# A change to a kernel

A Trainium2 kernel in raw Bass. Each change is traced through the code before it is run; then its result is given, and at the end why.

## The inputs

From the reference program:

~~~python
D_MODEL = 1024
BATCH = 1
SEQ = 512
DEPTH = 1
CHUNK = 64
HEAD_DIM = 64
RWKV_HEADS = 8
D_RWKV = RWKV_HEADS * HEAD_DIM
DECAY_LORA = 64
ICLR_LORA = 64
DECAY_SCALE = 0.606531
GN_EPS = 64e-5
ATT_HEADS = 8
D_ATT = ATT_HEADS * HEAD_DIM
IDX_HEADS = 8
IDX_DIM = 64
TOPK_MAX = 256
Q_BLOCK = 128
NORM_EPS = 1e-6
N_RWKV_COLS = 3 * D_RWKV + DECAY_LORA + ICLR_LORA + D_RWKV
N_DSA_COLS = 3 * D_ATT + D_ATT + IDX_HEADS * IDX_DIM + IDX_DIM + IDX_HEADS
N_MERGE_COLS = 2 * D_MODEL
N_IN = N_RWKV_COLS + N_DSA_COLS + N_MERGE_COLS
RWKV_SPLITS = (D_RWKV, 2 * D_RWKV, 3 * D_RWKV, 3 * D_RWKV + DECAY_LORA,
               3 * D_RWKV + DECAY_LORA + ICLR_LORA)
DSA_SPLITS = (D_ATT, 2 * D_ATT, 3 * D_ATT, 4 * D_ATT,
              4 * D_ATT + IDX_HEADS * IDX_DIM,
              4 * D_ATT + IDX_HEADS * IDX_DIM + IDX_DIM)
_first_inputs = first_inputs
_narrow_inputs = first_inputs
GRID_W = 64
CTX_LEN = 256
D_MIX = D_MODEL
CONV_CH = D_MIX // 2
CONV_WIDTH = 31
def setup_inputs(seed=0):
    out = dict(first_inputs(seed))
    for name, value in second_inputs(seed + 1).items():
        if name != "x":
            out[name + "_2"] = value
    for name, value in third_inputs(seed + 2).items():
        if name != "x":
            out[name + "_3"] = value
    return out
def setup_inputs(seed=0):
    import zlib
    import numpy as np
    out = dict(_drawn_inputs(seed))
    spreads = {}
    factors = {'q_gain': 5.89,
     'k_gain': 7.6,
     'b_mod_2': 2.92,
     'norm_mix_g_2': 8.0,
     'conv_b_2': 7.84,
     'conv_ln_g_2': 8.0,
     'conv_ln_b_2': 8.0,
     'rpb_2': 8.0,
     'norm_ffn_g_2': 6.184}
    for name, (base, spread) in spreads.items():
        noise = np.random.default_rng([zlib.crc32(name.encode()), seed]).standard_normal(out[name].shape)
        drawn = base * np.exp(spread * noise) if base else spread * noise
        out[name] = jnp.asarray(drawn.astype(out[name].dtype))
    for name, factor in factors.items():
        out[name] = (out[name] * factor).astype(out[name].dtype)
    return out
~~~

## The kernel

This version passes the check below. Parts that the changes do not touch are left out, as marked.

~~~python
from contextlib import ExitStack, nullcontext
import numpy as np
import concourse.bass as bass
from concourse import mybir
F32 = mybir.dt.float32
ALU = mybir.AluOpType
ACT = mybir.ActivationFunctionType
AXX = mybir.AxisListType.X
MUL, ADD, SUB, MAX, MIN = ALU.mult, ALU.add, ALU.subtract, ALU.max, ALU.min
P = 128
T = 512
D = 1024
KD = D // P
TB = T // P
L = 256
HD = 64
BIG = 1e30
BANKS = 8
RING = 4
# ... lines 20 to 31 left out
        self.sem, self.total, self.base = sem, 0, 0
# ... lines 33 to 35 left out
    def at(self, n):
        return self.base + n
# ... lines 38 to 40 left out
    def __call__(self, ins, sig=None, step=1):
# ... lines 42 to 46 left out
    def after(self, sig, n):
        self.eng.wait_ge(sig.sem, sig.at(n))
# ... lines 49 to 71 left out
    first = np.clip(query - 8, 0, 48)
# ... lines 73 to 90 left out
class Chip:
# ... lines 92 to 108 left out
        self.ps = ctx.enter_context(nc.psum_tensor("ps", [P, BANKS, 512], F32))
        self.S = {}
# ... lines 111 to 117 left out
        first = len(block1_plan(arrays) + block2_mixer_plan(arrays))
# ... lines 119 to 134 left out
    def meet(self, eng):
        for sem, n in self.ends:
# ... lines 137 to 140 left out
    def counter(self, name):
        if name not in self.S:
            self.S[name] = Counter(self.ctx.enter_context(self.nc.semaphore(name)))
# ... lines 144 to 146 left out
    def v(self, name, i=0, n=None):
        a, w = AT[name]
        return self.vec[:, a + i:a + i + (n or 1)]
# ... lines 150 to 157 left out
    def slot(self, i, n=1, kt=None):
# ... lines 159 to 165 left out
    def stream(self, sp, upto):
        upto = min(upto, len(self.plan))
        while self.issued < upto:
# ... lines 169 to 172 left out
            sources, kt, c = self.plan[i]
# ... lines 174 to 177 left out
            dst = self.block_view(i)
            for src, c0, n in sources:
                if len(src.shape) == 2:
                    dst = self.slots[self.slot_of[i]][:, 0:kt * c]
                    sp.dma_start(dst, src).then_inc(sig.sem, 16)
                elif src.shape[1] < kt:
                    sp.dma_start(dst[:, c0:c0 + src.shape[1], 0:n], src).then_inc(sig.sem, 16)
                else:
                    sp.dma_start(dst[:, :, c0:c0 + n], src).then_inc(sig.sem, 16)
# ... lines 187 to 192 left out
    def weight_parts(self, i):
        w = self.block_view(i)
# ... lines 195 to 202 left out
    def block_view(self, i):
        _, kt, c = self.plan[i]
        return self.slots[self.slot_of[i]][:, 0:kt * c].rearrange("p (k c) -> p k c", k=kt)
    def block_wait(self, eng, i):
        eng.wait_ge(*self.arrived[i])
def blocks(w, c0, c1):
    kt = w.shape[0] // P
    width = min(SLOT // kt, 512)
    out = []
    for c in range(c0, c1, width):
        n = min(width, c1 - c)
        out.append(([(w[:, c:c + n].rearrange("(k p) c -> p k c", p=P), 0, n)], kt, n))
    return out
def joined(w, parts):
# ... lines 217 to 221 left out
def nothing(*engine):
# ... lines 223 to 231 left out
def weight_sums(ch, i):
    return seq(*[weight_sum(ch, i, n) for n in range(4)])
def activation_sum(ch, n, source=None):
# ... lines 235 to 239 left out
def activation_sums(ch, source=None):
    return seq(*[activation_sum(ch, n, source) for n in range(4)])
PRODUCTS = (1, 6, 7, 5, 3, 4, 2)
PLAIN_FIRST = (1, 2, 6, 7, 5, 3, 4)
def seven_tiles(ch, tiles, b, natural, dst, before=None, plain_first=False):
# ... lines 245 to 247 left out
    def first(a, act, ps, sig):
        if before:
            before(a)
        a(act.copy(d11, ps.rearrange("p (m t) -> p m t", m=2)), None if plain_first else sig)
        if plain_first:
            a(act.copy(d12, ps.rearrange("p (m t) -> p m t", m=2)), sig)
    def add(*steps, after_copy=False):
        def part(v, dve, ps, sig):
            if after_copy:
                v.after(by_act, copied)
            for out, x, op in steps:
                got = ps.rearrange("p (m t) -> p m t", m=2)
                v(dve.tensor_tensor(out, x, got, op), sig if out is steps[-1][0] else None)
        return part
# ... lines 262 to 268 left out
def seven_into_stream(ch, tiles, b, n, source, room, gains=None):
# ... lines 270 to 274 left out
    def first(a, act, ps, sig):
        a(act.copy(u, taken(ps)), sig)
# ... lines 277 to 300 left out
STREAM_DONE = [2, 3, 0, 1, 6, 7, 4, 5]
def norm_beside_seven(norm, beside, summed=True):
# ... lines 303 to 309 left out
    beside.add(5, scalar=squares(6, norm.square(0), norm.square(1)), vector=None)
    beside.add(6, scalar=squares(7, norm.square(2), norm.square(3)), vector=norm.gather(1))
    beside.add(7, vector=seq(norm.gather(2), norm.gather(3)))
    beside.add(12, scalar=squares(13, norm.square(4), norm.square(5), norm.square_quarter(0)))
    beside.add(12, vector=seq(norm.gather(4), norm.gather(5)))
# ... lines 315 to 324 left out
def project(ch, nblocks, tiles, ahead=None, extra_sync=None, vector_first=None, vector_after=None, scalar_after=None,
            banks=BANKS, tensor_beside={}, vector_beside={}, scalar_beside={}, norm=None, normed_from=0, order=None, split=None,
            joined=None, early=None):
    nc = ch.nc
    first = ch.used
    R = banks
    order = order or list(range(R))
    if ahead is None:
        ahead = RING3 if first >= ch.third_block else RING
# ... lines 334 to 337 left out
    def shape(t):
        b, kind, where, src, ntok, _ = t
        c = ch.plan[first + b][2] if b is not None else P
        if kind == "T":
            return min(P, c - where), ntok
        if kind == "N":
            return P, c
        if isinstance(kind, tuple):
            return P, T if kind[0] == "W" else kind[2] - kind[1]
# ... lines 347 to 350 left out
    meet = nothing if joined else ch.meet
    with nullcontext(ch.block) as block:
        @block.sync
        def _(sp):
            meet(sp)
            if extra_sync:
                extra_sync(sp)
            ch.stream(sp, first + nblocks + ahead)
        @block.tensor
        def _(pe):
            last = -1
            if joined:
                pe.wait_ge(by_act.sem, by_act.at(0))
                pe.wait_ge(by_dve.sem, by_dve.at(0))
            meet(pe)
            tensor_beside.get(-1, nothing)(pe)
            if split:
                count, half_ready, between = split
                ch.block_wait(pe, first)
                half_ready(pe)
                for n in range(count):
                    _, _, where, src, ntok, _ = tiles[n]
                    for k in range(2):
                        pe.matmul(ch.ps[:, order[n], 0:ntok], ch.block_view(first)[:, k, where:where + P], src[:, k, 0:ntok],
                                  start=k == 0, stop=False)
                    between.get(n, nothing)(pe)
# ... lines 377 to 388 stand in the diff
                i = first + b if b is not None else None
                if b is not None and b != last:
                    ch.block_wait(pe, i)
                    last = b
                if n >= R:
                    if tiles[n - R][5][1] is not None:
                        pe.wait_ge(by_dve.sem, by_dve.at(int(nv[n - R])))
                    else:
                        pe.wait_ge(by_act.sem, by_act.at(int(na[n - R])))
                m, f = shape(t)
                bank = ch.ps[:, order[n % R], :]
                if kind == "X":
                    pe.wait_ge(by_act.sem, by_act.at(int(na[where])))
                    ins = pe.transpose(bank[:, 0:P], src, ch.m("ident"))
                    ins.then_inc(ready.sem, 1)
                    ready.total += 1
                    tensor_beside.get(n, nothing)(pe)
                    continue
                w = ch.block_view(i)
                _, kt, c = ch.plan[i]
                if kind[0] == "W":
                    a_, b_, need_w, need_h = product_operands(ch, i, kind[1], src)
                    if need_w:
                        pe.wait_ge(weight_ready.sem, 4 * ch.sum_order[i] + need_w)
                    if (norm or src is not None) and need_h:
                        pe.wait_ge(h_ready.sem, h_ready.at(need_h))
                    for j in range(2):
                        if j == 1 and n - 0.5 in tensor_beside:
                            tensor_beside[n - 0.5](pe)
                        for k in range(4):
                            if n == normed_from and j == 0 and norm:
                                norm.wait(pe, k)
                            if n == normed_from + 1 and j == 0 and norm and kind[1] == 2:
                                norm.wait(pe, 4 + k)
                            cols = slice(j * P, (j + 1) * P)
                            st, mv = (b_[:, k, cols], a_[:, k, :]) if kind[2] else (a_[:, k, cols], b_[:, k, :])
                            ins = pe.matmul(bank[:, j * L:(j + 1) * L], st, mv, start=k == 0, stop=k == 3)
                elif kind == "M":
                    for k in range(kt):
                        for g in range(4):
# ... lines 429 to 435 stand in the diff
                            norm.wait(pe, k)
                        if k and n - 1 + k / kt in tensor_beside:
                            tensor_beside[n - 1 + k / kt](pe)
                        if kind == "T":
                            ins = pe.matmul(bank[0:m, 0:f], w[:, k, where:where + m], src[:, k, 0:ntok],
                                            start=k == 0, stop=k == kt - 1)
                        else:
                            c0 = kind[1] if isinstance(kind, tuple) else 0
                            ins = pe.matmul(bank[0:m, 0:f], src[:, k, where:where + P], w[:, k, c0:c0 + f],
                                            start=k == 0, stop=k == kt - 1)
                ins.then_inc(ready.sem, 1)
                ready.total += 1
                tensor_beside.get(n, nothing)(pe)
        @block.scalar
        def _(act):
            a = Line(act, ch.S["scalar_step"])
            if joined and ch.vector_end:
                act.wait_ge(*ch.vector_end)
            meet(act)
# ... lines 455 to 458 left out
            scalar_beside.get(-1, nothing)(a, act)
            for n, t in enumerate(tiles):
                if t[5][0] is not None:
                    m, f = shape(t)
                    a.after(ready, n + 1)
                    t[5][0](a, act, ch.ps[0:m, order[n % R], 0:f], by_act)
                scalar_beside.get(n, nothing)(a, act)
# ... lines 466 to 469 left out
        def _(dve):
            v = Line(dve, ch.S["vector_step"])
            if joined and ch.scalar_before:
                dve.wait_ge(*ch.scalar_before)
            meet(dve)
# ... lines 475 to 478 left out
            vector_beside.get(-1, nothing)(v, dve)
            for n, t in enumerate(tiles):
                if t[5][1] is not None:
# ... lines 482 to 485 left out
                    t[5][1](v, dve, ch.ps[0:m, order[n % R], 0:f], by_dve)
                vector_beside.get(n, nothing)(v, dve)
# ... lines 488 to 490 left out
    ch.used = first + nblocks
# ... lines 492 to 497 left out
    dst, bias, first = band
# ... lines 499 to 503 left out
def modulated(ch, tiles, nblocks, bands):
# ... lines 505 to 508 left out
    for kind, i in sorted(place, key=place.get):
        b = place[kind, i]
        if kind == "main":
# ... lines 512 to 524 left out
    dst, bias, first = band
# ... lines 526 to 531 left out
def copy_to(out):
    return (lambda a, act, ps, sig: a(act.copy(out, ps), sig), None)
def act_to(out, func, **kw):
    return (lambda a, act, ps, sig: a(act.activation(out, ps, func, **kw), sig), None)
def inverse_root(a, act, out, src, scale, eps, done):
    a(act.activation(out, src, ACT.Ln, bias=eps, scale=scale))
# ... lines 538 to 542 left out
class Norm:
    def __init__(self, ch, src, dst, ntok, gain, shift, bank, sq, room, tag="", order=None, banded=False):
        self.order, self.banded = order or list(range(src.shape[1])), banded
        self.ch, self.src, self.dst, self.n, self.gain, self.bias = ch, src, dst, ntok, gain, shift
        self.kt, self.bank = src.shape[1], ch.ps[:, bank, 0:ntok]
        self.sq, self.rstd, self.tmp = sq[:, :, 0:ntok], room[:, 0, 0:ntok], room[:, 1:3, 0:ntok]
# ... lines 549 to 552 left out
    def square(self, k):
        def part(a, act):
            if k >= 4:
                a.after(self.gathered, k - 3)
            a(act.square(self.room(k), self.src[:, self.order[k], :]), self.squares)
# ... lines 558 to 563 left out
    def sum(self, pe):
        pe.wait_ge(self.gathered.sem, self.gathered.at(self.kt - 2))
        pe.matmul(self.bank, self.ch.m("ones"), self.room(0), start=True, stop=False)
        pe.wait_ge(self.squares.sem, self.squares.at(self.kt))
        pe.matmul(self.bank, self.ch.m("ones"), self.room(self.kt - 1), start=False, stop=True).then_inc(self.sums.sem, 1)
        self.sums.total += 1
    def square_quarter(self, i):
        n, cols = self.order[6], slice(i * L, (i + 1) * L)
        def part(a, act):
            a(act.square(self.tmp[:, i, :].rearrange("p (m t) -> p m t", m=2), self.src[:, n:n + 2, cols]), self.squares)
# ... lines 574 to 590 left out
    def root(self, a, act):
        a.after(self.sums, 1)
        inverse_root(a, act, self.rstd, self.bank, 1.0 / (P * self.kt), self.ch.eps[:, 0:1], self.rooted)
    def add_shift(self, a, act):
        for k in range(self.kt if self.bias is not None else 0):
# ... lines 596 to 600 left out
    def scale(self, v, dve):
        v.after(self.rooted, 1)
        for k in range(self.kt):
# ... lines 604 to 606 left out
            v(dve.scalar_tensor_tensor(out, self.src[:, k, :], self.gain[k], self.rstd, MUL, MUL), self.scaled)
# ... lines 608 to 610 left out
class ChainedNorm:
    def __init__(self, ch, gain, gain2, sq, order):
        self.ch, self.order, self.kt, self.sq = ch, order, KD, sq
        self.src, self.dst, self.g, self.g2 = ch.xT, ch.hT, gain, gain2
        self.sum_bank, self.turn_bank, self.both_rooms, self.first_room = (ch.ps[:, i, :] for i in (0, 1, 6, 7))
        self.columns, self.both = ch.sm[:, 0:16].rearrange("p (k c) -> p k c", c=2), ch.sm[:, 16:24]
        self.r1, self.t, self.r2, self.half = (ch.sm[:, 168 + 4 * i:172 + 4 * i] for i in range(4))
        self.rows = sq[0:2, 0, :]
# ... lines 619 to 628 left out
    def square(self, k):
        def part(a, act):
            if k >= 4:
                a.after(self.sums, k - 3)
            a(act.square(self.sq[:, k % 4, :], self.src[:, self.order[k], :]), self.squares)
        return part
    def sum(self, k):
        def part(pe):
# ... lines 637 to 639 left out
            pe.matmul(self.sum_bank[0:2, :], self.columns[:, self.order[k], :], self.sq[:, k % 4, :], start=k == 0,
# ... lines 641 to 643 left out
    def copy_sums(self, a, act):
        a.after(self.sums, KD)
        a(act.copy(self.rows, self.sum_bank[0:2, :]), self.copied)
# ... lines 647 to 699 left out
def seq(*parts):
    def run(*engine):
        for part in parts:
            part(*engine)
    return run
class Beside:
    def __init__(self):
        self.tensor, self.scalar, self.vector = {}, {}, {}
    def add(self, where, tensor=None, scalar=None, vector=None):
        place = int(np.floor(where))
        for parts, key, part in ((self.tensor, where, tensor), (self.scalar, place, scalar),
                                 (self.vector, place, vector)):
            if part:
                parts[key] = seq(parts[key], part) if key in parts else part
    def project(self, ch, nblocks, tiles, **options):
        project(ch, nblocks, tiles, tensor_beside=self.tensor, scalar_beside=self.scalar,
                vector_beside=self.vector, **options)
def beside_stream(norm, n0=0):
# ... lines 718 to 723 left out
    kt = norm.kt
# ... lines 725 to 730 left out
def block1_start(ch, block):
    nc, A, ps = ch.nc, ch.A, ch.ps
    got_vec, got_masks, got_rest = ch.counters("vectors_loaded", "masks_loaded", "other_masks_loaded")
    got_x = ch.counters(*[f"x_loaded{i}" for i in range(4)])
    zeroed, conditions, squares, gathered, sums, rooted, rows, staged, turned, ready = ch.counters(
        "conditions_zeroed", "conditions_ready", "norm_squares", "norm_gathered", "norm_sums", "norm_root", "ada_rows",
        "rows_staged", "rows_turned", "h_ready")
# ... lines 738 to 740 left out
        ch.free_at[b] = (rows.sem, rows.at(n + 1))
    @block.sync
    def _(sp):
        def load(dst, src, got):
            sp.dma_start(dst, src).then_inc(got.sem, 16)
# ... lines 746 to 753 left out
    def modulation(pe, n):
        w = ch.block_view(ada[n])
# ... lines 756 to 767 left out
    def _(pe):
# ... lines 769 to 788 left out
    def _(act):
# ... lines 790 to 801 left out
        for n in range(4):
            a.after(rows, n + 1)
            a(act.copy(ch.mstage[:, n, :], ps[:, 4 + n % 2, 0:P]), staged)
    @block.vector
    def _(dve):
# ... lines 807 to 818 left out
        for n, first in enumerate(ADA_ORDER):
# ... lines 820 to 834 left out
def block1_rwkv_projection(ch):
# ... lines 836 to 838 left out
    for dst, first, b in outs:
# ... lines 840 to 858 left out
    at = [woven.index(t) for group in groups for t in group]
    beside = Beside()
    load = rwkv_prepare(ch, beside, at[1:5], at[5:9], at[13:17])
    with nullcontext(ch.block) as block:
        early = block1_start(ch, block)
        beside.project(ch, 16, woven, banks=4, ahead=1, extra_sync=load, joined=block, early=early)
def rwkv_prepare(ch, beside, k_at, r_at, g_at):
    ps = ch.ps
# ... lines 867 to 869 left out
    before, cum, inverse = ch.slot(8), ch.slot(5), ch.slot(10)
    aux = ch.counter("aux_loaded")
    (sq_ready, th_ready, products, lora_out, roots, cum_ready, exps, cml_ready, bonus_in) = ch.counters(
# ... lines 873 to 875 left out
    def load(sp):
        for dst, src in ((wup[0:64, :], ch.A["w_up"]), (wup[64:128, :], ch.A["a_up"])):
            sp.dma_start(dst, src).then_inc(aux.sem, 16)
            aux.total += 16
    def product(pe, *args):
        pe.matmul(*args, start=True, stop=True).then_inc(products.sem, 1)
        products.total += 1
# ... lines 883 to 907 left out
    def sigmoids(first):
        def part(a, act):
            for j in (first, first + 1):
                for i, (out, bias) in enumerate(((before, "w0"), (key, "a0"))):
                    a.after(products, 2 * j + i + 1)
# ... lines 913 to 915 left out
    def key_roots(a, act):
        for j in range(4):
            a.after(products, 9 + j)
# ... lines 919 to 937 left out
    def keys(v, dve):
# ... lines 939 to 956 left out
    def bonus(v, dve):
        for j in range(4):
            v.after(products, 13 + j)
# ... lines 960 to 965 left out
    beside.add(r_at[1], None, None, keys)
# ... lines 967 to 969 left out
    return load
def rwkv_within_chunks(ch):
    nc, ps = ch.nc, ch.ps
    nT, bT = ch.slot(4), ch.slot(6)
    vN, nN = ch.slot(11), ch.rslot(7)
    w1T, w2 = ch.slot(0), ch.slot(1)
    order = [0, 2, 1, 3, 4, 6, 5, 7]
    place = {h: q for q, h in enumerate(order)}
    room = ch.ring.rearrange("p r n -> p (r n)").rearrange("p (i n) -> p i n", n=2048)
# ... lines 979 to 984 stand in the diff
    def group(i, g):
        return room[:, i, g * 512:(g + 1) * 512].rearrange("p (n t) -> p n t", t=64)
    def keys(h, c):
        return slice(64 * (h % 2), 64 * (h % 2) + 64), h // 2, slice(c * 64, (c + 1) * 64)
    def wide(mask):
        return mask.unsqueeze(1).to_broadcast([P, 8, 64])
    plain = [("copy", D2, XD, D_), ("copy", XD2, D_, XD), ("copy", D_, XD2, D2), ("both", None, D2, None),
             ("add", INV, D_, INV), ("copy", D2, XD, D_), ("add", INV, D2, INV), ("copy", XD2, INV, "I"),
             ("copy", D2, XO, XD2), ("add", D_, D2, INV), ("add", D_, D2, D_), ("add", D_, D2, D_),
             ("copy", XD, LK, D_), ("w2", None, XD, "v")]
    with nullcontext(ch.block) as block:
        @block.tensor
        def _(pe):
            n = 0
            ch.meet(pe)
            rows_left = iter(range(16))
            def turn_rows():
# ... lines 1002 to 1006 left out
                for j in range(4):
                    ins = pe.transpose(ps[:, R + i % 2, j * P:(j + 1) * P],
# ... lines 1009 to 1011 left out
            def free(unit):
                if unit >= R:
                    pe.wait_ge(evacuated.sem, evacuated.at(unit - R + 1))
            def ready(ins):
                ins.then_inc(products.sem, 1)
                products.total += 1
            for q in (0, 1, 4, 5):
                free(n + 1)
                for s in range(4):
                    for par in range(2):
                        for e in range(2):
                            rows, j, tok = keys(order[q + 2 * e], 2 * s + par)
                            ins = pe.matmul(ps[64 * par:64 * par + 64, (n + e) % R, s * P:(s + 1) * P], nT[rows, j, tok],
                                            ch.W[rows, 6:8, j * 512 + tok.start:j * 512 + tok.stop], start=True, stop=True)
                            if s == 3 and par == 1:
# ... lines 1027 to 1029 left out
            for g in (0, 2):
                free(n + 1)
                for jj in range(2):
                    for s in range(4):
                        for par in range(2):
                            for e in range(2):
                                rows, j, tok = keys(order[2 * (g + e) + jj], 2 * s + par)
                                ins = pe.matmul(ps[64 * par:64 * par + 64, (n + e) % R,
                                                   (4 * jj + s) * 64:(4 * jj + s + 1) * 64],
                                                bT[rows, j, tok], nT[rows, j, tok], start=True, stop=True)
                                if jj == 1 and s == 3 and par == 1:
# ... lines 1041 to 1045 left out
            for how, _, left, right in plain:
                if how == "w2":
                    pe.wait_ge(copied.sem, copied.at(8))
                for unit in range(8 if how == "both" else 4):
                    g = unit // 2 if how == "both" else unit
                    pe.wait_ge(evacuated.sem, evacuated.at(before[g]))
                    free(n)
                    bank = n % R
                    for q in (unit,) if how == "both" else (2 * unit, 2 * unit + 1):
                        h = order[q]
                        for s in range(4):
                            for par in range(2):
                                rows = slice(64 * par, 64 * par + 64)
# ... lines 1059 to 1061 left out
                                else:
                                    k = 4 * (q % 2) + s
                                    cols = slice(k * 64, (k + 1) * 64)
                                    moving = (ch.half_mask("I")[rows] if right == "I" else
                                              vN[rows, s, h * HD:(h + 1) * HD] if right == "v" else mat(right, par, q, s))
                                ins = pe.matmul(ps[rows, bank, cols], mat(left, par, q, s), moving, start=True, stop=True)
# ... lines 1068 to 1070 left out
                    if unit == 0:
                        turn_rows()
                before = list(after)
            for jp in range(2):
                free(n + 1)
                for jj in range(2):
                    for s in range(4):
                        for e in range(2):
                            for par in range(2):
                                odd = (e + par) % 2
                                h = 2 * (2 * jp + jj) + odd
                                ins = pe.matmul(ps[64 * odd:64 * odd + 64, (n + par) % R,
                                                   (4 * jj + s) * 64:(4 * jj + s + 1) * 64],
                                                nN[64 * par:64 * par + 64, s, h * HD:(h + 1) * HD],
                                                mat(D_, par, place[h], s), start=True, stop=True)
# ... lines 1086 to 1091 stand in the diff
            ch.meet(act)
# ... lines 1093 to 1098 stand in the diff
            v = Line(dve, ch.S["vector_step"])
            n = 0
            ch.meet(dve)
            for q in (0, 2, 1, 3, 4, 6, 5, 7):
                v.after(products, n + 1)
                both = room[:, D_:LK + 1:LK, q * 256:(q + 1) * 256].rearrange("p i (s t) -> p s i t", t=64)
                mask = ch.half_mask("L16", 2).rearrange("p (i t) -> p i t", t=64)
                v(dve.tensor_tensor(both, ps[:, n % R, :].rearrange("p (s i t) -> p s i t", i=2, t=64),
                                    mask.unsqueeze(1).to_broadcast([P, 4, 2, 64]), MUL), evacuated)
                n += 1
            for g in range(4):
                v.after(products, n + 1)
                bank = ps[:, n % R, :].rearrange("p (n t) -> p n t", t=64)
                v(dve.tensor_tensor(group(XD, g), bank, wide(ch.half_mask("U16")), MUL))
                v(dve.tensor_tensor(group(XO, g), bank, wide(ch.half_mask("Uoff")), MUL))
                v(dve.tensor_tensor(group(INV, g), group(XD, g), wide(ch.half_mask("I")), ADD), evacuated)
                n += 1
            for how, out, _, _ in plain:
                for unit in range(8 if how == "both" else 4):
                    v.after(products, n + 1)
                    bank = ps[:, n % R, :].rearrange("p (n t) -> p n t", t=64)
                    if how == "both":
                        pair = ps[:, n % R, :].rearrange("p (s i t) -> p i s t", i=2, t=64)
                        inv, xd = (room[:, i, unit * 256:(unit + 1) * 256].rearrange("p (s t) -> p s t", t=64)
                                   for i in (INV, XD))
                        v(dve.tensor_tensor(inv, pair[:, 1], inv, ADD))
                        v(dve.tensor_copy(xd, pair[:, 0]), evacuated)
                    elif how == "copy":
                        v(dve.tensor_copy(group(out, unit), bank), evacuated)
                    elif how == "add":
                        v(dve.tensor_tensor(group(out, unit), bank, group(INV, unit), ADD), evacuated)
                    else:
                        h = order[2 * unit]
# ... lines 1132 to 1143 stand in the diff
    w1T, u = ch.slot(0), ch.slot(1)
    bN, kN, vN = ch.slot(9), ch.slot(10), ch.slot(11)
    states = [ch.rpiece(c)[:, 0:256].rearrange("p (j v) -> p j v", v=HD) for c in range(8)]
    tmp = ch.rpiece(8)[:, 0:256].rearrange("p (j v) -> p j v", v=HD)
    end = ch.sm[:, 64:96].rearrange("p (j c) -> p j c", c=8)
    u_sum, u_ready, s_sum, s_ready = ch.counters("u_sum", "u_ready", "state_sum", "state_ready")
    v_keys = ch.slot(4)
    def key_values(c):
        def part(pe):
            s, rows = c // 2, slice(64 * (c % 2), 64 * (c % 2) + 64)
            if c >= 2:
                pe.wait_ge(s_ready.sem, s_ready.at(c))
            for j in range(4):
                for e in range(2):
                    cols = slice((2 * j + e) * HD, (2 * j + e + 1) * HD)
                    pe.matmul(ps[64 * e:64 * e + 64, 6 + c % 2, j * HD:(j + 1) * HD], kN[rows, s, cols], vN[rows, s, cols],
                              start=j == 0, stop=False, skip_group_check=True)
        return part
    def read_state(c):
        def part(pe):
            rows = slice(64 * (c % 2), 64 * (c % 2) + 64)
            pe.wait_ge(s_ready.sem, s_ready.at(c + 1))
            for j in range(4):
                for e in range(2):
                    keys = slice(64 * e, 64 * e + 64)
                    ins = pe.matmul(ps[rows, 4 + e, j * HD:(j + 1) * HD], w1T[keys, j, c * 64:(c + 1) * 64], states[c][keys, j, :], start=True, stop=True)
            ins.then_inc(u_sum.sem, 1)
            u_sum.total += 1
        return part
    def write_state(c):
        def part(pe):
            s, rows = c // 2, slice(64 * (c % 2), 64 * (c % 2) + 64)
            if c > 0:
                pe.wait_ge(u_ready.sem, u_ready.at(c))
            for j in range(4):
                for e in range(2):
                    cols = slice((2 * j + e) * HD, (2 * j + e + 1) * HD)
                    ins = pe.matmul(ps[64 * e:64 * e + 64, 6 + c % 2, j * HD:(j + 1) * HD], bN[rows, s, cols],
                                    u[rows, s, cols], start=False, stop=j == 3, skip_group_check=True)
            ins.then_inc(s_sum.sem, 1)
            s_sum.total += 1
        return part
    def update(v, dve):
        v(dve.memset(states[0], 0.0), s_ready)
        for c in range(8):
            s, rows = c // 2, slice(64 * (c % 2), 64 * (c % 2) + 64)
            if c > 0:
                v.after(u_sum, c)
                got = ps[rows, 4:6, 0:256].rearrange("p e (j v) -> p j e v", v=HD)
                part = u[rows, s, :].rearrange("p (j e v) -> p j e v", e=2, v=HD)
                v(dve.tensor_tensor(part, got, part, ADD), u_ready)
            if c < 7:
                v.after(s_sum, c + 1)
                got = ps[:, 6 + c % 2, 0:256].rearrange("p (j v) -> p j v", v=HD)
# ... lines 1198 to 1211 stand in the diff
    u, vN, yT = ch.slot(1), ch.slot(11), ch.slot(2)
    states = [ch.rpiece(c)[:, 0:256].rearrange("p (j v) -> p j v", v=HD) for c in range(8)]
    mb = [ch.rpiece(9 + i).rearrange("p (s t) -> p s t", t=P) for i in range(4)]
    mI = ch.m4("mUI")
    cen, sq = ch.slot(0), [ch.rpiece(9 + i) for i in range(4)]
    q, k = ch.slot(9), ch.slot(10)
    grams, masked, y_sum, y_out, sums, cen_out, sq_out, roots = ch.counters(
        "grams", "grams_masked", "y_sum", "y_out", "y_means", "y_centred", "y_squares", "y_roots")
    B0 = 2
# ... lines 1221 to 1236 left out
    def pair_output(j):
        def part(pe):
# ... lines 1239 to 1242 left out
            for c in range(8):
                for e in range(2):
                    rows = slice(64 * e, 64 * e + 64)
                    pe.matmul(ps[rows, bank, c * 64:(c + 1) * 64], states[c][rows, j, :], rdT[rows, j, c * 64:(c + 1) * 64],
                              start=c == 0, stop=False, skip_group_check=True)
            for s in range(4):
                cols = slice(s * P, (s + 1) * P)
                for i, rows_of in enumerate((u, vN)):
                    for e in range(2):
                        rows, hc = slice(64 * e, 64 * e + 64), slice((2 * j + e) * HD, (2 * j + e + 1) * HD)
# ... lines 1253 to 1278 left out
    def centre(v, dve):
        for j in range(4):
            v.after(sums, j + 1)
            v(dve.scalar_tensor_tensor(cen[:, j, :], ps[:, B0 + j, :], -1.0 / HD, yT[:, j, :], MUL, ADD), cen_out)
# ... lines 1283 to 1290 left out
    def take_output(j):
        def part(a, act):
            a.after(y_sum, j + 1)
            a(act.copy(yT[:, j, :], ps[:, B0 + 4 + j % 2, :]), y_out)
# ... lines 1295 to 1299 left out
    def take_roots(a, act):
        for j in range(4):
            a.after(sums, 5 + j)
            a(act.activation(sq[j], ps[:, B0 + j, :], ACT.Ln, bias=ch.eps[:, 1:2], scale=1.0 / HD))
# ... lines 1304 to 1306 left out
    beside = Beside()
# ... lines 1308 to 1312 left out
    beside.add(4, seq(*[mean(j) for j in range(4)]), None, centre)
    beside.add(4.5, None, square)
    beside.add(4.5, seq(*[square_mean(j) for j in range(4)]), take_roots, finish)
    tiles = [(3 * b, "T", j * P, ch.hT, T, copy_to(dst[:, j, :])) for b, dst in ((0, q), (1, k)) for j in range(4)]
    beside.project(ch, 4, tiles, banks=2, ahead=1)
def head_norm(ch, beside, places, tiles, mask, width, bank, sq, rt, eps_col=0):
    ps = ch.ps
# ... lines 1320 to 1350 left out
    for i, n in enumerate(places[:len(tiles)]):
# ... lines 1352 to 1354 left out
class Attention:
    def __init__(self, ch, units, scale, bank, width, room, sinks=False):
        self.ch, self.units, self.scale, self.sinks = ch, units, scale, sinks
# ... lines 1358 to 1360 left out
        self.bank = bank
        wide = room.rearrange("p k t -> p (k t)")
        self.S = [wide[:, i * 768:(i + 1) * 768] for i in range(3)]
# ... lines 1364 to 1369 left out
        self.N = len(units)
        self.turns = self.N + 5
        self.group, g = [], 0
        for u in units:
# ... lines 1374 to 1380 left out
    def score(self, pe, i):
        if i < self.N:
            u = self.units[i]
            if i >= 2:
                pe.wait_ge(self.softened.sem, self.softened.at(i - 1))
                if self.units[i - 2]["plain"]:
                    pe.wait_ge(self.plain_scaled.sem, self.plain_scaled.at(i - 1))
            for k, c0 in u["keys"]:
# ... lines 1389 to 1392 left out
    def tensor(self, i):
        def part(pe):
# ... lines 1395 to 1397 left out
            if 2 <= i < self.N + 2:
                u = self.units[i - 2]
# ... lines 1400 to 1407 left out
            if 3 <= i < self.N + 3:
                u, gi = self.units[i - 3], self.group[i - 3]
# ... lines 1410 to 1419 left out
    def vector(self, i):
        def part(v, dve):
            if i < self.N:
                u, s, stat = self.units[i], self.S[i % 3], self.st[:, i % 4, :]
# ... lines 1424 to 1440 left out
            if 1 <= i < self.N + 1:
# ... lines 1442 to 1478 left out
    def spread(self, beside, places, first=0):
        for n, i in enumerate(range(first, self.turns)):
            beside.add(places[min(n, len(places) - 1)], self.tensor(i), self.scalar(i), self.vector(i))
class PairAttention:
    def __init__(self, ch, pairs, scale, bank, rooms, cols, lag=2, between={}, sets=1):
        self.ch, self.pairs, self.scale, self.bank, self.sets = ch, pairs, scale, bank, sets
# ... lines 1485 to 1488 left out
        self.S, self.pT = pieces[0:2 * self.depth], pieces[2 * self.depth:2 * self.depth + 4]
# ... lines 1490 to 1493 left out
        self.N = len(pairs)
# ... lines 1495 to 1554 left out
    def vector(self, i):
        def part(v, dve):
            if i < self.N:
# ... lines 1558 to 1561 left out
                for a in range(2):
                    b, w = u["bias"][a], u["biased"]
                    S, got = self.S[2 * (i % self.depth) + a][:, 0:w], self.scored(i, a)[:, 0:w]
                    if len(b.shape) == 3:
                        S, got = (x.rearrange("p (n c) -> p n c", c=b.shape[2]) for x in (S, got))
# ... lines 1567 to 1599 left out
    def spread(self, beside, places):
        for i in range(self.turns):
            where = places[min(i, len(places) - 1)]
# ... lines 1603 to 1623 left out
    tiles = [(0, "T", j * P, ch.hT, T, copy_to(iq[:, j, :])) for j in range(4)]
    keyed = (keys_and_weights, None)
    tiles += [(1, "T", 0, ch.hT, T, keyed)]
    tiles, n = modulated(ch, tiles, 2, bands2(ch, 5, 10))
    beside = Beside()
# ... lines 1629 to 1633 left out
    beside.project(ch, n, tiles, banks=6)
def dsa_scores(ch):
    ps = ch.ps
# ... lines 1637 to 1640 left out
    units = [(s, h) for s in range(1, 4) for h in range(8)]
# ... lines 1642 to 1686 left out
    pairs, both = [], (slice(0, 64), slice(64, 128))
# ... lines 1688 to 1697 left out
    beside = Beside()
    att = PairAttention(ch, pairs, HD ** -0.5, 3, [ch.slot(0, 2).rearrange("p k t -> p (k t)"), ch.spare[:, :]], T)
    att.spread(beside, [-1] * 2 + halves(0, 8))
    beside.project(ch, 2, tiles, banks=3)
# ... lines 1702 to 1711 left out
    tiles = [(2 * i + 1, "T", j * P, ch.hT, T, act_to(ga[:, 4 * i + j, :], ACT.Sigmoid)) for i in range(2) for j in range(4)]
    bands = gate_bands(ch) + bands2(ch, 10, 12)
    rows = [(b, "M", 0, None, T, copy_to(ch.mstage[:, i, :])) for i, b in enumerate((2, 4, 5, 6))]
    tiles = gates + tiles[0:4] + rows[0:1] + tiles[4:8] + rows[1:4]
    tiles += [turn_beside_choice(ch, band, i, m) for i, (band, m) in enumerate(zip(bands, (8, 13, 14, 15)))]
    project(ch, 7, tiles, banks=4, tensor_beside={-1: score_tensor}, scalar_beside={-1: score_scalar},
            vector_beside={-1: score_vector}, vector_after=dsa_select(ch))
    merged, gb, y, yb, tmp = ga, ch.slot(0, 2), ch.slot(2), ch.slot(11), ch.slot(9)
    tiles = []
# ... lines 1721 to 1724 left out
            tiles.append((b, "T", j * P, y, T, (None, part)))
# ... lines 1726 to 1728 left out
    tiles, beside, opened = [], Beside(), ch.counter("f_sigmoids")
# ... lines 1730 to 1734 left out
        seven_tiles(ch, tiles, b, False, dst, plain_first=b == 0)
        for n, quarter in ([(1, 0), (4, 3), (5, 1), (6, 2)] if b == 0 else quarters_done(b)):
            beside.add(7 * b + n, scalar=silu_quarter(ch, dst[quarter], 6 * b + n, ACT.Sigmoid, opened))
    tiles = [t[0:3] + (ch.hT,) + t[4:] for t in tiles]
# ... lines 1739 to 1747 left out
            tiles.append((2 + b, "T", j * P, yb, T, (None, part)))
    beside.project(ch, 4, tiles)
    tiles = []
# ... lines 1751 to 1758 left out
    beside = Beside()
# ... lines 1760 to 1771 left out
    beside.add(2, scalar=context_squares)
    beside.add(3, vector=context_gathers)
    beside.add(4, context.sum, seq(context.root, context.add_shift, norm.warm), context.scale)
    beside.project(ch, 2, tiles, banks=6, extra_sync=load)
# ... lines 1776 to 1791 left out
def conv_taps(ch, vpad, y, j):
    def run(v, dve):
        for w in range(31):
            src, tap = vpad[:, j, w:w + T], ch.v("conv_w_2", 4 * w + j)
# ... lines 1796 to 1803 left out
    ps = ch.ps
# ... lines 1805 to 1857 left out
def neighbourhood_attention(ch, block, finish_convolution):
# ... lines 1859 to 1870 left out
    pairs, both = [], (slice(0, 64), slice(64, 128))
    for j in range(4):
        def close(line, dve, ps, sig, j=j):
            line(dve.tensor_copy(by_token(out[:, j, :]), by_band(ps)), sig)
        for s, (group, near) in enumerate(((0, v[0:2]), (1, shifted[0:2]), (3, shifted[1:3]), (4, v[2:4]))):
            kind = (0, 1, 1, 2)[s]
            bias = [tab[(2 * j + a) % 4][:, 256 * kind:1024].rearrange("p (n c) -> p n c", c=256)[:, ::3 - kind, :]
                    for a in range(2)]
            pairs.append(dict(
                q=[q[rows, j, s * P:(s + 1) * P] for rows in both], k=[k[rows, j, :] for rows in both],
                keys=[(0, 64 * group, 256), (256, T, L)], bias=bias, biased=T, cols=T,
# ... lines 1882 to 1885 left out
    ch.free_at[block] = (multiplied.sem, multiplied.at(2))
# ... lines 1887 to 1906 left out
    beside = Beside()
# ... lines 1908 to 1911 left out
    beside.project(ch, 0, [], extra_sync=load)
# ... lines 1913 to 1931 left out
    tiles = [(0, "T", j * P, hcT, L, copy_to(k[:, j, T:T + L])) for j in range(4)]
# ... lines 1933 to 1936 left out
        tiles.append((1, "T", j * P, ch.hT, T, copy_to(a_[:, j, :])))
        def part_a(a, act, ps, sig, j=j):
            a(act.activation(sig_g[:, j, :], ps, ACT.Sigmoid), sig)
        def part_v(v_, dve, ps, sig, j=j):
            v_(dve.tensor_tensor(by_token(vpad[:, j, 15:15 + T]), by_band(a_[:, j, :]), by_band(sig_g[:, j, :]), MUL), sig)
        tiles.append((2, "T", j * P, ch.hT, T, (part_a, part_v)))
    tiles += [(0, "T", j * P, ch.hT, T, copy_to(k[:, j, 0:T])) for j in range(4)]
    tiles += [(3, "T", j * P, ch.hT, T, copy_to(q[:, j, :])) for j in range(4)]
# ... lines 1945 to 1952 left out
    tiles += [(4, "N", s * P, ch.hT, T, (take_values(s), None)) for s in range(4)]
    (total, square_total), (square, take_root, finish), (centre, scale) = conv_norm(ch, y, ch.slot(5), ch.slot(6), 7)
    vector_beside = {5 + 2 * j: conv_taps(ch, vpad, y, j) for j in range(4)}
    project(ch, 5, tiles, banks=7, vector_first=clear_ends,
            vector_after=seq(clear_context_bias(ch, norm), scale_table(ch, 0), scale_table(ch, 1), centre, scale), norm=norm,
            normed_from=4, ahead=2, extra_sync=load_tables, tensor_beside={20: total, 22: square_total},
            scalar_beside={20: square, 22: take_root}, vector_beside=vector_beside)
    neighbourhood_attention(ch, ch.used - 1, finish)
    both, tiles, out = ch.slot(7, 2), [], ch.used
# ... lines 1962 to 1983 left out
    beside = Beside()
    norm_beside_seven(norm, beside, summed=False)
# ... lines 1986 to 1992 left out
    beside.add(5, vector=seq(weigh, gain_pairs))
    with nullcontext(ch.block) as block:
        beside.project(ch, 2, tiles, banks=6, ahead=RING + 1, extra_sync=load)
        ch.keep_parts(ch.ring[:, 3, :], [ch.spare[:, 0:2048], ch.spare[:, 2048:4096]])
        rows = route(ch, norm, block, len(tiles))
# ... lines 1998 to 2008 left out
def route(ch, norm, block, ntiles):
    ps = ch.ps
# ... lines 2011 to 2028 left out
    def _(sp):
# ... lines 2030 to 2034 left out
    def _(pe):
# ... lines 2036 to 2093 left out
    def _(act):
# ... lines 2095 to 2111 left out
    def _(dve):
# ... lines 2113 to 2139 left out
def experts(ch, block, rows_there, gains_there):
    nc, ps = ch.nc, ch.ps
# ... lines 2142 to 2149 left out
    rows = ch.slot(4)[:, 1, :]
# ... lines 2151 to 2153 left out
    first = ch.used
# ... lines 2155 to 2176 left out
    def _(sp):
        ch.stream(sp, first + 12 * E_ + RING3)
    @block.tensor
    def _(pe):
# ... lines 2181 to 2317 left out
    def _(act):
# ... lines 2319 to 2347 left out
    def _(dve):
# ... lines 2349 to 2373 left out
        def add(e, some=range(8)):
            for i in some:
                n = (LAST_ORDER if e == E_ - 1 else scatter_order)[i]
                v.after(scattered, 8 * e + i + 1)
                v(dve.scalar_tensor_tensor(ch.xT[:, n, :], ps[:, scatter_banks(e, i // 2)[i % 2], :],
                                           ch.mod2[:, 40 + n, 0:1], ch.xT[:, n, :], MUL, ADD), added)
# ... lines 2380 to 2403 left out
    def _(pool):
# ... lines 2405 to 2408 left out
    ch.used = first + 12 * E_
# ... lines 2410 to 2431 left out
    ps = ch.ps
# ... lines 2433 to 2491 left out
    beside.add(1, scalar=deviation)
# ... lines 2493 to 2495 left out
def window_attention(ch):
# ... lines 2497 to 2505 left out
    units = []
# ... lines 2507 to 2612 left out
def even_layer(ch):
# ... lines 2614 to 2633 left out
    norm = Norm(ch, ch.xT, ch.hT, T, [ch.v("norm_g_odd_3", i) for i in range(8)], None, 7, ch.slot(9), ch.slot(0),
                order=STREAM_DONE)
# ... lines 2636 to 2660 left out
def head_scaled(ch, v, dve, h, done):
    root = head_roots(ch)[1][:, 4 * h:4 * h + 4].unsqueeze(2).to_broadcast([P, 4, P])
    out, got = (x.rearrange("p (s v) -> p s v", v=P) for x in (ch.slot(8)[:, h, :], ch.ps[:, 3 + h % 2, :]))
    v(dve.tensor_tensor(out, got, root, MUL), done)
def odd_tail(ch, G):
# ... lines 2666 to 2669 left out
    banks = (5, 6, 7, 3)
# ... lines 2671 to 2701 left out
def odd_group(ch, G, norm, block):
# ... lines 2703 to 2781 left out
    def products(i):
# ... lines 2783 to 2882 left out
    def step(i):
        def part(v, dve):
            for d in range(2):
                c = i if d == 0 else 7 - i
                new = state(d, c + 1 if d == 0 else c - 1)
                got = ps[:, 3 + d, :].rearrange("p (h v) -> p h v", v=P)
# ... lines 2889 to 2960 left out
def odd_layer(ch, norm):
# ... lines 2962 to 2964 left out
    return add_to_stream(ch, ch.slot(4), 8, 1, Norm(
        ch, ch.xT, ch.xT, T, [ch.v("final_norm_g_3", i) for i in range(8)], None, 7, ch.slot(0), ch.slot(1)),
        {-1: seq(gate(0), gate(1), scale(2), scale(3), gate(2), gate(3))}, roots, tensor_first=seq(turn(0), turn(1)),
        order=[0, 1, 2, 6, 3, 4, 5], split=(4, heads(2), {1: seq(turn(2), turn(3)), 3: heads(4)}))
# ... lines 2969 to 2993 left out
def write_out(ch, norm, out):
    done = ch.counter("output_written")
    rows = out.rearrange("(k p) t -> p k t", p=P)
    with nullcontext(ch.block) as block:
        @block.scalar
        def _(act):
# ... lines 3000 to 3002 left out
        def _(dve):
# ... lines 3004 to 3006 left out
        def _(sp):
# ... lines 3008 to 3055 left out
~~~

## The check

Each version is built for the chip and then run in the instruction-level simulator with its race detector on. The run must end, and the outputs must be finite and agree with the reference within bounds. A version can fail by a data race, a semaphore race, a deadlock, NaN or inf, wrong values, a read of memory that it has not written, or a refusal by the build. The simulator fills memory that was never written with NaN and refuses most reads of bytes that still belong to an earlier tile.

## Change 1, to the kernel above

~~~diff
--- before.py
+++ after.py
@@ -377,12 +377,15 @@
             if early:
                 count, half_ready, between = early
                 for n in range(count):
-                    b, _, where, src, ntok, _ = tiles[n]
+                    b, kind, where, src, ntok, _ = tiles[n]
                     ch.block_wait(pe, first + b)
                     for k in range(4):
                         half_ready(pe, k)
-                        pe.matmul(ch.ps[:, order[n], 0:ntok], ch.block_view(first + b)[:, k, where:where + P], src[:, k, 0:ntok],
-                                  start=k == 0, stop=False)
+                        w = ch.block_view(first + b)[:, k, :]
+                        if kind == "N":
+                            pe.matmul(ch.ps[:, order[n], 0:T], src[:, k, where:where + P], w, start=k == 0, stop=False)
+                        else:
+                            pe.matmul(ch.ps[:, order[n], 0:ntok], w[:, where:where + P], src[:, k, 0:ntok], start=k == 0, stop=False)
                     between.get(n, nothing)(pe)
             for n, t in enumerate(tiles):
                 b, kind, where, src, ntok, ev = t
@@ -429,7 +432,8 @@
                             ins = pe.matmul(bank[32 * g:32 * g + 32, 0:P], ch.csil[:, k, :],
                                             w[:, k, g * P:(g + 1) * P], start=k == 0, stop=k == kt - 1)
                 else:
-                    for k in range(2 if split and n < split[0] else 4 if early and n < early[0] else 0, kt):
+                    begin = 2 if split and n < split[0] else 4 if early and n < early[0] else 0
+                    for k in range(begin, kt):
                         if early and n == 0:
                             early[1](pe, k)
                         if n == normed_from and norm:
@@ -979,6 +983,7 @@
     D_, XD, XO, LK, D2, XD2, INV = range(7)
     products, evacuated, turned, copied = ch.counters("chunk_products", "chunk_evacuated", "turned", "turned_copied")
     R, ends = 6, []
+    units = 8 + 4 + 12 * 4 + 8 + 4
     pairs = [(ch.slot(2), vN), (ch.slot(4), nN), (ch.slot(6), ch.slot(9)), (ch.slot(7), ch.slot(10))]
     def mat(i, par, q, s):
         return room[64 * par:64 * par + 64, i, q * 256 + s * 64:q * 256 + s * 64 + 64]
@@ -1086,6 +1091,7 @@
                                 if jj == 1 and s == 3 and e == 1:
                                     ready(ins)
                 n += 2
+            pe.wait_ge(evacuated.sem, evacuated.at(units - 4))
         @block.scalar
         def _(act):
             a = Line(act, ch.S["scalar_step"])
@@ -1093,6 +1099,12 @@
             for i in range(16):
                 a.after(turned, i + 1)
                 a(act.copy(pairs[i // 4][1][:, i % 4, :], ps[:, R + i % 2, :]), copied)
+            for jp in range(2):
+                for par in range(2):
+                    unit = units - 4 + 2 * jp + par
+                    a.after(products, unit + 1)
+                    rows = w1T[:, 2 * jp:2 * jp + 2, :].rearrange("p j (s q t) -> p j s q t", q=2, t=64)[:, :, :, par, :]
+                    a(act.copy(rows, ps[:, unit % R, :].rearrange("p (j s t) -> p j s t", j=2, t=64)))
             ends.append(a.last)
         @block.vector
         def _(dve):
@@ -1132,12 +1144,6 @@
                         rows = w2.rearrange("p s (h v) -> p h s v", v=HD)[:, h:h + 3:2]
                         v(dve.tensor_copy(rows, ps[:, n % R, :].rearrange("p (j s v) -> p j s v", j=2, v=HD)), evacuated)
                     n += 1
-            for jp in range(2):
-                for par in range(2):
-                    v.after(products, n + 1)
-                    rows = w1T[:, 2 * jp:2 * jp + 2, :].rearrange("p j (s q t) -> p j s q t", q=2, t=64)[:, :, :, par, :]
-                    v(dve.tensor_copy(rows, ps[:, n % R, :].rearrange("p (j s t) -> p j s t", j=2, t=64)), evacuated)
-                    n += 1
             ch.left(ends[0], v.last)
 def rwkv_chain(ch):
     nc, ps = ch.nc, ch.ps
@@ -1198,14 +1204,14 @@
                 v(dve.tensor_tensor(tmp, got, states[c], ADD))
                 v(dve.tensor_tensor(states[c + 1], tmp, end[:, :, c:c + 1].to_broadcast([P, 4, HD]), MUL), s_ready)
     beside = Beside()
-    beside.add(-1, seq(key_values(0), write_state(0), key_values(1)), None, update)
-    places = [-0.5, -0.25, 0.25, 0.5, 1.0, 1.25, 1.75, 1.75, 2.25, 2.25, 2.75, 2.75, 3]
+    beside.add(-1, None, None, update)
     for c in range(1, 8):
-        beside.add(places[2 * c - 2], read_state(c))
+        beside.add(c / 2 - 0.75, read_state(c))
         if c < 7:
-            beside.add(places[2 * c - 1], write_state(c) if c == 6 else seq(write_state(c), key_values(c + 1)))
+            beside.add(c / 2 - 0.5, write_state(c) if c == 6 else seq(write_state(c), key_values(c + 1)))
     tiles = [(0, "N", s * P, ch.hT, T, copy_to(v_keys[:, s, :])) for s in range(4)]
-    beside.project(ch, 1, tiles, banks=2, ahead=4)
+    begun = seq(ch.meet, key_values(0), write_state(0), key_values(1))
+    beside.project(ch, 1, tiles, banks=2, ahead=4, extra_sync=ch.meet, joined=ch.block, early=(1, nothing, {0: begun}))
 def rwkv_output(ch):
     nc, ps = ch.nc, ch.ps
     rdT, bT, kdT, bonus, gate = ch.slot(5), ch.slot(6), ch.slot(7), ch.slot(8), ch.slot(3)
~~~

### Trace

1. The diff, hunk by hunk.
 - Hunk 1 (`project`, early loop): takes `kind`; an "N" tile gets `src[:, k, where:where + P]` as stationary and `w` as moving, into `ps[:, order[n], 0:T]`.
 - Hunk 2: `begin` names the old expression for the first k.
 - Hunk 3 (`rwkv_within_chunks`): `units = 8 + 4 + 12 * 4 + 8 + 4`.
 - Hunk 4: the tensor queue ends with a wait on `evacuated` at `units - 4`.
 - Hunk 5: the scalar queue gets four copies from bank `unit % R` into `w1T` (slot 0), waiting on `products`.
 - Hunk 6: the vector queue loses its four `w1T` copies and their `evacuated` increments.
 - Hunk 7 (`rwkv_chain`): new places for the state products; the first ones go into `begun`, run after an early half of tile 0; the block is joined.

2. Hunk 1, by hand for the chain: `early=(1, nothing, {0: begun})`, so n = 0 only, b = 0, kind "N", where = 0. For k = 0..3 the stationary operand is [128, 128] of `ch.hT` and the moving operand is row k of the weight block. The output is bank `order[0]` = 0, partitions 0..127. `v_keys[:, s, :]` takes the tile's c columns, and `0:T` is 512 columns, one 2 KiB bank. Operands are in SBUF and the output in PSUM, which is legal for TensorE. `half_ready(pe, k)` is `nothing(*engine)`, which accepts two arguments. For a "T" tile the operands and output are as before.

3. Hunk 2: for n = 0, `begin` = 4, so k = 4..7 run with `start=k == 0` false and `stop` at k = 7. The group opened at k = 0 in bank 0 is continued. `begun` writes banks 6 and 7 only (`6 + c % 2`), so no other `start` clears bank 0 between the halves. The value is unchanged, and this closes.

4. Hunk 3: is 72 the number of units? The tensor loops give it. `for q in (0, 1, 4, 5)` makes two units each through `(n + e) % R`: 8, units 0..7. `for g in (0, 2)` makes two each: 4, units 8..11. `plain` has rows of 4, 4, 4 and 2 entries, 14 in all: one "both" (8 units), one "w2" (4 units), and 12 "copy" or "add" entries (48 units). That is 60, units 12..71, with w2 at 68..71. Then `for jp in range(2)` makes two units each by `(n + par) % R` and `n += 2`: units 72..75. The total is 76.

5. The vector queue confirms the count without any omitted line: 8 trips, then 4, then the `plain` loop with one `n += 1` per unit, so n = 72 when the removed loop began. That loop waited for `products` at 73..76 and read banks 72 % 6 = 0, 1, 2, 3. The constant 72 therefore counts w2 but leaves out the four `w1T` units, although `units - 4` is used as the index of the first of those.

6. Hunk 5 with real numbers. `unit = units - 4 + 2 * jp + par` is 68, 69, 70, 71. The waits are `a.after(products, unit + 1)`, thus 69..72, and the banks read are 2, 3, 4, 5. These are w2 units, which the vector queue also reads at n = 68..71. So `w1T` receives w2 products, and units 72..75 in banks 0..3 are read by nobody. The bytes read have been written, since each w2 unit fills both partition halves and all eight column groups, so no NaN follows from this.

7. Are those reads ordered against the next writers of the banks? The last jp trip calls `free(n + 1)` with n = 74, which is `pe.wait_ge(evacuated.sem, evacuated.at(75 - 6 + 1))`, at 70. It then writes units 74 and 75 into banks 2 and 3. `evacuated` is now raised only by the vector queue. The vector's copies of units 68 and 69 satisfy the wait at 70.

8. The new scalar copies of units 68 and 69 read the same banks 2 and 3, and carry no `evacuated` signal: `a(act.copy(rows, ps[:, unit % R, :]...))` ends without a signal. Could `copied` order them? Its 16 increments come from the loop before these copies, so none lies after the read. The scalar Line's own step is not waited for by the tensor queue in these loops. Nothing orders the TensorE write of bank 2 (unit 74) after the scalar read of bank 2, nor the same for bank 3. The scalar read needs only `products` at 69, so nothing orders it after the write either.

9. The scalar and vector reads of units 68..71 also touch the same bank with no order between them. The Trainium skill's PSUM page lists a ScalarE read beside a VectorE read of one bank and quadrant as a collision, and reports wrong data from it. Whether the simulator counts that pair is not needed, because step 8 already has a read against a write.

10. Hunk 4: the wait is at 68, while the vector queue raises `evacuated` 72 times. It can be met, so there is no hang, but it leaves w2 evacuations 71 and 72 uncovered. The early product of the chain writes bank 0. Its last vector reader is unit 66, count 67, which is covered; under the wrong indices the scalar copies read banks 2..5, so bank 0 itself is clear.

11. Hunk 6: the four removed increments at 73..76 have no remaining waiter. The largest wait in `free` is for unit 75, at 70, and `before[g]` concerns earlier units. `ends.append(a.last)` still passes the scalar's end on to `ch.left`. No deadlock follows here.

12. Hunk 7: with `joined=ch.block` the tensor queue skips its opening meet, and `begun` starts with `ch.meet` before `key_values(0)`. Reads of `kN`, `vN`, `u` and `w1T` come after that point. For c = 1..7 the places run -0.25, 0, 0.25, 0.5, 0.75, 1, ... up to 2.75; with kt = 8 each quarter is a visited k = 2, 4 or 6, and integers are visited at tile ends. For tile 0, `begin` = 4, so key -0.25 is n - 1 + 6/8, which is reached. No `read_state` is dropped. `write_state(0)` adds to the group opened by `key_values(0)`, and the later order is kept. The scalar and vector starts depend on `ch.vector_end` and `ch.scalar_before`, whose setting is left out.

13. Ranking. The miscount gives two faults: wrong contents in `w1T`, which would appear as values at the final comparison, and the unordered scalar read against the TensorE write in banks 2 and 3. The second is missing order in the program itself, independent of timing, and a race detector meets it during the run, before outputs are compared. A data race is the forecast, with wrong values as the fallback.

Verdict before the run: it fails with a data race (chance of passing: 4 in 100).

### Result

The version failed with a data race.

~~~text
PsumBankConflict: PSUM bank conflict (core 0): Activation READ(ps) and the earlier DVE READ(ps) both use PSUM bank 2, partitions 0-31, and nothing orders them: the earlier instruction is DVE instruction #198 and engine Activation is only synchronized with DVE instructions through #194.
Prior Instruction I-2697 : DVE TensorCopy wait:S[chunk_products]>=85 out=[dt.float32@work_set+2048:[[24576, 128], [128, 2], [512, 4], [1, 64]]] in=[dt.float32@ps_set+1024:[[4096, 128], [1, 512]]]  update:S[chunk_evacuated]++1
Current Instruction I-2445 : ACT TensorCopy wait:S[chunk_products]>=85 out=[dt.float32@work_set:[[24576, 128], [128, 8], [1, 64]]] in=[dt.float32@ps_set+1024:[[4096, 128], [1, 512]]]  update:S[scalar_step]++1
~~~

## Trying a fix

Steps 4 to 6 and 9 found it: 72 omits four units, so scalar reads w2's unit 68 in bank 2, waiting like DVE's copy. The count must be 76. Unit 72 then uses bank 0, the early product's bank, so one `copied` signal and wait must order that read too.

~~~diff
--- before.py
+++ after.py
@@ -984,5 +984,5 @@
     products, evacuated, turned, copied = ch.counters("chunk_products", "chunk_evacuated", "turned", "turned_copied")
     R, ends = 6, []
-    units = 8 + 4 + 12 * 4 + 8 + 4
+    units = 8 + 4 + 12 * 4 + 8 + 4 + 4
     pairs = [(ch.slot(2), vN), (ch.slot(4), nN), (ch.slot(6), ch.slot(9)), (ch.slot(7), ch.slot(10))]
     def mat(i, par, q, s):
@@ -1093,4 +1093,5 @@
                 n += 2
             pe.wait_ge(evacuated.sem, evacuated.at(units - 4))
+            pe.wait_ge(copied.sem, copied.at(17))
         @block.scalar
         def _(act):
@@ -1105,5 +1106,5 @@
                     a.after(products, unit + 1)
                     rows = w1T[:, 2 * jp:2 * jp + 2, :].rearrange("p j (s q t) -> p j s q t", q=2, t=64)[:, :, :, par, :]
-                    a(act.copy(rows, ps[:, unit % R, :].rearrange("p (j s t) -> p j s t", j=2, t=64)))
+                    a(act.copy(rows, ps[:, unit % R, :].rearrange("p (j s t) -> p j s t", j=2, t=64)), copied)
             ends.append(a.last)
         @block.vector
~~~

The scalar copies now take units 72 to 75 from banks 0 to 3, after the vector reads that `free` covers. The 17th `copied` increment frees bank 0 for the early product, and the closing wait at 72 matches the vector's total. All products precede the new wait, so it can be met. The remaining risk is the joined start: the vector queue's start waits on `ch.scalar_before`, whose setting is left out. Chance of passing: 80 in 100.

The patched version passed the check.

The check passes with units 72 to 75 and the extra wait together; neither hunk was run alone, so the wait's need rests on the printed lines, and the patched version was not run on a chip. The patch cures the fault and keeps the scalar copies. It gives up the early product's overlap with the first `w1T` copy. The check also found no fault in the joined start that the forecast left open; the lines that set `ch.scalar_before` are left out, so its order cannot be read here.

## Why change 1 failed

The rule that decides the case, that two engines on one PSUM bank and quadrant need an order even when both only read, comes from the message and the Trainium skill's PSUM page. Before the change Vector made both the w2 and the `w1T` copies in one queue, and the chain's products came after its opening meet.

A chip would be harmed: the page measures a collision error and wrong data for this read pair when they overlap. `w1T` would also receive w2 products.

The trace in hindsight. Steps 4 to 6 decided it. Step 13 is false where it says of the TensorE write against the Scalar read that "a race detector meets it during the run": the reported pair is Activation READ and DVE READ of bank 2, the pair of step 9. Its "two faults" also leaves that pair out of the count. The result settles step 9's doubt, "Whether the simulator counts that pair": it does. The hazard of step 8, the write of units 74 and 75 against Scalar's reads in banks 2 and 3, is absent from the patched version, where Scalar reads those very units after their products. The starts of the joined block in step 12 rest on left-out lines.

To carry over. When work moves to another engine's queue and its running index becomes a constant, recount that constant from the producer loops, then check which other engine reads or writes each resulting PSUM bank and what orders the two.
